# Folding the completion semaphore of the relative-bias scratch store into the y-store semaphore

A Trainium2 kernel in raw Bass, reviewed for correctness before it was run.

## The reference

~~~python
import jax, jax.numpy as jnp
from jax import lax
import numpy as np
D_MODEL = 2048
BATCH = 1
SEQ = 1024
DEPTH = 1
CHUNK = 64
EPS = 1e-6
NEG_INF = -1e30
A_HEADS = 6
A_DK = 128
A_DV = 128
A_QF = A_HEADS * A_DK
A_WIDTH = A_HEADS * A_DV
B_HEADS = 5
B_DH = 128
B_WIDTH = B_HEADS * B_DH
B_PREV_CHUNKS = 8
B_BAND = B_PREV_CHUNKS + 1
REL_CLIP = 128
C_HEADS = 5
C_DK = 64
C_DV = 128
C_QK = C_HEADS * C_DK
C_WIDTH = C_HEADS * C_DV
ROPE_BASE = 10000.0
D_MIX = A_WIDTH + B_WIDTH + C_WIDTH
SPLIT_SIZES = (A_QF, A_QF, A_WIDTH, A_WIDTH,
               B_WIDTH, B_WIDTH, B_WIDTH, B_WIDTH,
               C_QK, C_QK, C_WIDTH, C_WIDTH)
D_IN = 2 * A_QF + 2 * A_WIDTH + 4 * B_WIDTH + 2 * C_QK + 2 * C_WIDTH
kernel_name = "hybrid_hgrn2_bandattn_retention"
def rmsnorm(x, gain):
    x32 = x.astype(jnp.float32)
    y = x32 * lax.rsqrt(jnp.mean(x32 * x32, axis=-1, keepdims=True) + EPS)
    return (y * gain.astype(jnp.float32)).astype(x.dtype)
def split_columns(t):
    parts, start = [], 0
    for size in SPLIT_SIZES:
        parts.append(t[..., start:start + size])
        start += size
    return parts
def hgrn2_group(q, f_logit, i, lb, gain):
    f32 = jnp.float32
    bsz, s, _ = q.shape
    n = s // CHUNK
    lb = lb.astype(f32)
    z = f_logit.astype(f32)
    log_f = jnp.logaddexp(jnp.log(lb), jnp.log1p(-lb) + jax.nn.log_sigmoid(z))
    k = (1.0 - lb) * jax.nn.sigmoid(-z)
    q = jax.nn.silu(q.astype(f32)) * (A_DK ** -0.5)
    def to_chunks(t, d):
        return t.reshape(bsz, n, CHUNK, A_HEADS, d).transpose(1, 0, 3, 2, 4)
    qc, kc, gc = to_chunks(q, A_DK), to_chunks(k, A_DK), to_chunks(log_f, A_DK)
    vc = to_chunks(i.astype(f32), A_DV)
    causal = jnp.tril(jnp.ones((CHUNK, CHUNK), dtype=bool))
    def step(state, inp):
        qn, kn, vn, gn = inp
        b = jnp.cumsum(gn, axis=2)
        b_last = b[:, :, -1:, :]
        o_inter = jnp.einsum('bhtk,bhkv->bhtv', qn * jnp.exp(b), state)
        diff = b[:, :, :, None, :] - b[:, :, None, :, :]
        decay = jnp.exp(jnp.where(causal[:, :, None], diff, -jnp.inf))
        scores = jnp.einsum('bhtsk,bhsk->bhts', qn[:, :, :, None, :] * decay, kn)
        o = o_inter + jnp.einsum('bhts,bhsv->bhtv', scores, vn)
        new_state = (jnp.exp(b_last[:, :, 0, :])[..., None] * state
                     + jnp.einsum('bhsk,bhsv->bhkv', kn * jnp.exp(b_last - b), vn))
        return new_state, o
    s0 = jnp.zeros((bsz, A_HEADS, A_DK, A_DV), f32)
    _, o = lax.scan(step, s0, (qc, kc, vc, gc))
    o = o * lax.rsqrt(jnp.mean(o * o, axis=-1, keepdims=True) + EPS) * gain.astype(f32)
    return o.transpose(1, 0, 3, 2, 4).reshape(bsz, s, A_WIDTH)
def band_attention_group(q, k, v, rel_bias):
    f32 = jnp.float32
    bsz, s, _ = q.shape
    n = s // CHUNK
    def to_chunks(t):
        return t.reshape(bsz, n, CHUNK, B_HEADS, B_DH).transpose(0, 3, 1, 2, 4)
    qc, kc, vc = to_chunks(q), to_chunks(k), to_chunks(v)
    pad = ((0, 0), (0, 0), (B_PREV_CHUNKS, 0), (0, 0), (0, 0))
    band_idx = jnp.arange(n)[:, None] + jnp.arange(B_BAND)[None, :]
    k_band = jnp.pad(kc, pad)[:, :, band_idx].reshape(bsz, B_HEADS, n, B_BAND * CHUNK, B_DH)
    v_band = jnp.pad(vc, pad)[:, :, band_idx].reshape(bsz, B_HEADS, n, B_BAND * CHUNK, B_DH)
    q_pos = jnp.arange(CHUNK)
    k_pos = jnp.arange(B_BAND * CHUNK) - B_PREV_CHUNKS * CHUNK
    rel = q_pos[:, None] - k_pos[None, :]
    bias = rel_bias[:, jnp.clip(rel, -REL_CLIP, REL_CLIP) + REL_CLIP].astype(f32)
    valid = (jnp.arange(n)[:, None] + jnp.arange(B_BAND * CHUNK)[None, :] // CHUNK) >= B_PREV_CHUNKS
    scores = jnp.einsum('bhnqd,bhnkd->bhnqk', qc, k_band, preferred_element_type=f32)
    scores = scores * (B_DH ** -0.5) + bias[None, :, None]
    scores = jnp.where(valid[None, None, :, None, :], scores, NEG_INF)
    p = jax.nn.softmax(scores, axis=-1)
    o = jnp.einsum('bhnqk,bhnkd->bhnqd', p.astype(v_band.dtype), v_band, preferred_element_type=f32)
    return o.transpose(0, 2, 3, 1, 4).reshape(bsz, s, B_WIDTH)
def apply_rotary(t, cos, sin):
    t1, t2 = t[..., :C_DK // 2], t[..., C_DK // 2:]
    c, s = cos[None, :, None, :], sin[None, :, None, :]
    return jnp.concatenate([t1 * c - t2 * s, t1 * s + t2 * c], axis=-1)
def retention_group(q, k, v, cos, sin):
    f32 = jnp.float32
    bsz, s, _ = q.shape
    n = s // CHUNK
    q = apply_rotary(q.astype(f32).reshape(bsz, s, C_HEADS, C_DK), cos, sin)
    k = apply_rotary(k.astype(f32).reshape(bsz, s, C_HEADS, C_DK), cos, sin) * (C_DK ** -0.5)
    def to_chunks(t, d):
        return t.reshape(bsz, n, CHUNK, C_HEADS, d).transpose(0, 3, 1, 2, 4)
    qc, kc = to_chunks(q, C_DK), to_chunks(k, C_DK)
    vc = to_chunks(v.astype(f32).reshape(bsz, s, C_HEADS, C_DV), C_DV)
    log_gamma = jnp.log1p(-jnp.exp2(-5.0 - jnp.arange(C_HEADS, dtype=f32)))
    pos = jnp.arange(CHUNK, dtype=f32)
    rel = pos[:, None] - pos[None, :]
    decay_mask = jnp.where(rel >= 0, jnp.exp(log_gamma[:, None, None] * jnp.maximum(rel, 0.0)), 0.0)
    scores = jnp.einsum('bhnik,bhnjk->bhnij', qc, kc) * decay_mask[None, :, None]
    o_intra = jnp.einsum('bhnij,bhnjv->bhniv', scores, vc)
    k_dec = kc * jnp.exp(log_gamma[:, None] * (CHUNK - 1 - pos)[None, :])[None, :, None, :, None]
    d_state = jnp.einsum('bhnjk,bhnjv->bhnkv', k_dec, vc)
    chunk_decay = jnp.exp(log_gamma * CHUNK)[None, :, None, None]
    def step(state, ds):
        return chunk_decay * state + ds, state
    s0 = jnp.zeros((bsz, C_HEADS, C_DK, C_DV), f32)
    _, prev_state = lax.scan(step, s0, d_state.transpose(2, 0, 1, 3, 4))
    prev_state = prev_state.transpose(1, 2, 0, 3, 4)
    q_dec = qc * jnp.exp(log_gamma[:, None] * (pos + 1.0)[None, :])[None, :, None, :, None]
    o = o_intra + jnp.einsum('bhnik,bhnkv->bhniv', q_dec, prev_state)
    o = o * lax.rsqrt(jnp.mean(o * o, axis=-1, keepdims=True) + EPS)
    return o.transpose(0, 2, 3, 1, 4).reshape(bsz, s, C_WIDTH)
def hybrid_layer(x, w_in, norm_gain, lb, hgrn_gain, rel_bias, w_out, cos, sin):
    h = rmsnorm(x, norm_gain)
    proj = jnp.einsum('bsd,de->bse', h, w_in)
    aq, af, ai, ag, bq, bk, bv, bg, cq, ck, cv, cg = split_columns(proj)
    ya = hgrn2_group(aq, af, ai, lb, hgrn_gain).astype(x.dtype) * jax.nn.silu(ag)
    yb = band_attention_group(bq, bk, bv, rel_bias).astype(x.dtype) * jax.nn.silu(bg)
    yc = retention_group(cq, ck, cv, cos, sin).astype(x.dtype) * jax.nn.silu(cg)
    y = jnp.concatenate([ya, yb, yc], axis=-1)
    return x + jnp.einsum('bse,ed->bsd', y, w_out)
def setup_inputs(seed: int = 0) -> dict:
    key = jax.random.key(seed)
    ks = jax.random.split(key, 8)
    x = jax.random.normal(ks[0], (BATCH, SEQ, D_MODEL), jnp.float32)
    w_in = jax.random.normal(ks[1], (DEPTH, D_MODEL, D_IN), jnp.float32) * D_MODEL ** -0.5
    norm_gain = 1.0 + 0.05 * jax.random.normal(ks[2], (DEPTH, D_MODEL), jnp.float32)
    lb_logits = 0.5 * jax.random.normal(ks[3], (DEPTH, A_QF), jnp.float32)
    hgrn_norm_gain = 1.0 + 0.05 * jax.random.normal(ks[4], (DEPTH, A_DV), jnp.float32)
    rel_bias = 0.1 * jax.random.normal(ks[5], (DEPTH, B_HEADS, 2 * REL_CLIP + 1), jnp.float32)
    w_out = jax.random.normal(ks[6], (DEPTH, D_MIX, D_MODEL), jnp.float32) * D_MIX ** -0.5
    final_gain = 1.0 + 0.05 * jax.random.normal(ks[7], (D_MODEL,), jnp.float32)
    return {"x": x, "w_in": w_in, "norm_gain": norm_gain, "lb_logits": lb_logits,
            "hgrn_norm_gain": hgrn_norm_gain, "rel_bias": rel_bias, "w_out": w_out,
            "final_gain": final_gain}
def reference(x, w_in, norm_gain, lb_logits, hgrn_norm_gain, rel_bias, w_out, final_gain):
    s = x.shape[1]
    lb_all = jnp.cumsum(jax.nn.softmax(lb_logits.astype(jnp.float32), axis=0), axis=0)
    lb_all = lb_all - lb_all[0:1]
    inv_freq = ROPE_BASE ** (-jnp.linspace(0.0, 1.0, C_DK // 2, dtype=jnp.float32))
    ang = jnp.arange(s, dtype=jnp.float32)[:, None] * inv_freq[None, :]
    cos, sin = jnp.cos(ang), jnp.sin(ang)
    for layer in range(DEPTH):
        x = hybrid_layer(x, w_in[layer], norm_gain[layer], lb_all[layer], hgrn_norm_gain[layer],
                         rel_bias[layer], w_out[layer], cos, sin)
    return rmsnorm(x, final_gain)
_drawn_inputs = setup_inputs
def setup_inputs(seed=0):
    import zlib
    import numpy as np
    out = dict(_drawn_inputs(seed))
    spreads = {}
    factors = {'hgrn_norm_gain': 3.414, 'rel_bias': 29.628}
    for name, (base, spread) in spreads.items():
        noise = np.random.default_rng([zlib.crc32(name.encode()), seed]).standard_normal(out[name].shape)
        drawn = base * np.exp(spread * noise) if base else spread * noise
        out[name] = __import__('jax').numpy.asarray(drawn.astype(out[name].dtype))
    for name, factor in factors.items():
        out[name] = (out[name] * factor).astype(out[name].dtype)
    return out
~~~

## The kernel before

This version passed the check below.

Parts that the change does not touch are left out, as marked.

~~~python
from contextlib import ExitStack
import numpy as np
import concourse.bass as bass
from concourse import mybir
F32 = mybir.dt.float32
F32R = mybir.dt.float32r
I8 = mybir.dt.int8
ALU = mybir.AluOpType
ACT = mybir.ActivationFunctionType
AX_X = mybir.AxisListType.X
P = 128
D_MODEL, SEQ = 2048, 1024
KB = D_MODEL // P
GRAN = 4
NG = KB // GRAN
BLK = SEQ // P
HALF = 512
EPS = 1e-6
NEG_INF = -1e30
SAFE = 40.0
A_HEADS, A_DK = 6, 128
B_HEADS, B_DH, B_BAND = 5, 128, 5
C_HEADS, C_DK = 5, 64
REL = 2 * 128 + 1
BAND = B_BAND * P
A0, B0, C0 = 0, A_HEADS, A_HEADS + B_HEADS
UNITS = A_HEADS + B_HEADS + C_HEADS
TA, TB = 0, 4 * A_HEADS
TC = TB + 4 * B_HEADS
TO = TC + 3 * C_HEADS
TILES = TO + D_MODEL // P
LEVELS = [64, 32, 16, 8, 4, 2, 1]
NL = len(LEVELS)
# ... lines 34 to 36 left out
M0_B, M1_B = A_HEADS * A_M0, A_HEADS * A_M1
M0_C, M1_C = M0_B + B_HEADS * B_M0, M1_B + B_HEADS * B_M1
M0_O = M0_C + C_HEADS * C_M0
def shape_tables():
# ... lines 41 to 56 left out
    cos = np.tile(np.cos(ang).astype(np.float32).T, (4, 1))
    sin = np.tile(np.sin(ang).astype(np.float32).T, (4, 1))
# ... lines 59 to 68 left out
def build(nc, xT, w, gain, lbl, hgain, relb, fgain, ident_d, level_d, start_d, swap_d, rot_d, dec_d, outT):
    y_dram = nc.dram_tensor("y_scratch", (UNITS, P, SEQ), F32, kind="Internal").ap()
    rel_dram = nc.dram_tensor("rel_scratch", (B_HEADS, BAND + P), F32, kind="Internal").ap()
    with ExitStack() as ctx:
        def sb(name, shape, dt=F32):
            return ctx.enter_context(nc.sbuf_tensor(name, shape, dt))
        def sem(name):
            return ctx.enter_context(nc.semaphore(name))
# ... lines 77 to 80 left out
        w_lo = [sb(f"w_lo{q}", [P, GRAN, P], F32R) for q in range(NG)]
        arena = sb("arena", [P, 16, SEQ])
        rstd = sb("rstd", [P, SEQ])
        ident = sb("ident", [P, P])
# ... lines 85 to 97 left out
        def arr(n):
            return arena[:, n, :]
        relrow = arena[0:B_HEADS, 7, 0:REL]
        level_f32 = arena[:, 8, 0:NL * P].rearrange("p (l t) -> p l t", l=NL)
        start_f32 = arena[:, 9, 0:HALF]
        def blocks(n):
            return arena[:, n, :].rearrange("p (c t) -> p c t", c=BLK)
        T1, T2, T3, GATE, VT, V, Y = range(7)
        Q, K, B, LV0, LV1, SC, ST, KDT, QE = range(7, 16)
        BQ, BK, BP0, BP1, BT0, BT1, BIAS = range(7, 14)
        CQK, CK, CQD, CSC, CST, CKT, CCOS, CSIN, CDEC = range(7, 16)
        LV = [LV0, LV1]
        bias = arena[:, BIAS, 0:BAND]
        BP, BT = [BP0, BP1], [BT0, BT1]
        swap = arena[:, CDEC, 512:512 + P]
        dec = arena[:, CDEC, 0:2 * P + 2]
        scan_mask = sb("scan_mask", [P, HALF], I8)
        prj = [ctx.enter_context(nc.psum_tensor(f"prj{n}", [P, SEQ], F32)) for n in range(2)]
        mix = [ctx.enter_context(nc.psum_tensor(f"mix{n}", [P, SEQ], F32)) for n in range(2)]
        def mixb(n):
            return mix[n][:, :].rearrange("p (c t) -> p c t", c=BLK)
        const_in = sem("const_in")
        gain_in = sem("gain_in")
        x_in = [sem(f"x_in{n}") for n in range(4)]
        w_in = [sem(f"w_in{n}") for n in range(NG)]
        w_hi_done = sem("w_hi_done")
        w_split = sem("w_split")
        w_used = sem("w_used")
        tile_evicted = sem("tile_evicted")
        filled = [sem("mix0_filled"), sem("mix1_filled")]
        drained = [sem("mix0_drained"), sem("mix1_drained")]
        h_hi = sem("h_hi")
        ones_ready = sem("ones_ready")
        h_lo = sem("h_lo")
        sq_ready = sem("sq_ready")
        sq_used = sem("sq_used")
        start_dve = sem("start_dve")
        lb_exp = sem("lb_exp")
        masks_ready = sem("masks_ready")
        rms_log = sem("rms_log")
        rstd_ready = sem("rstd_ready")
        rel_wide = sem("rel_wide")
        rel_out = sem("rel_out")
        silu_clamped = sem("silu_clamped")
        silu_exp = sem("silu_exp")
        silu_log = sem("silu_log")
        silu_sig = sem("silu_sig")
        silu_done = sem("silu_done")
        z_ready = sem("z_ready")
        z_clamped = sem("z_clamped")
        z_exp = sem("z_exp")
        z_log = sem("z_log")
        z_sig = sem("z_sig")
        z_loglb = sem("z_loglb")
        z_under = sem("z_under")
        z_sum = sem("z_sum")
        logf_ready = sem("logf_ready")
        b_ready = sem("b_ready")
        k_ready = sem("k_ready")
        lb_copied = sem("lb_copied")
        lv_diff = sem("lv_diff")
        lv_exp = sem("lv_exp")
        lv_ready = sem("lv_ready")
        qe_exp = sem("qe_exp")
        qe_ready = sem("qe_ready")
        kd_diff = sem("kd_diff")
        kd_exp = sem("kd_exp")
        kd_ready = sem("kd_ready")
        end_ready = sem("end_ready")
        state_ready = sem("state_ready")
        osq_ready = sem("osq_ready")
        orms_ready = sem("orms_ready")
        y_ready = sem("y_ready")
        y_stored = sem("y_stored")
        bias_in = sem("bias_in")
        bias_ready = sem("bias_ready")
        p_max = sem("p_max")
        p_exp = sem("p_exp")
        p_inv = sem("p_inv")
        p_ready = sem("p_ready")
        ctab_in = sem("ctab_in")
# ... lines 179 to 190 left out
        out_stored = sem("out_stored")
        block = ctx.enter_context(nc.Block())
        XS = [T1, T2, T3, GATE]
        SQ = [VT, V]
        YS = [12, 13, 14, 15]
        @block.sync
        def _(sp):
            def load_x(d):
                if d >= 4:
                    sp.wait_ge(h_lo, d - 3)
                    sp.wait_ge(sq_ready, d - 3)
                sp.dma_start(arr(XS[d % 4]), xT[d]).then_inc(x_in[d % 4], 16)
            def load_w(g, first=False):
                for q in range(NG):
                    if not first:
                        sp.wait_ge(w_split, g * NG + (q + 1 - NG))
                    sp.dma_start(w_raw[q][:], w[g, :, q]).then_inc(w_in[q], 16)
            sp.dma_start(gain_sb[:], gain).then_inc(gain_in, 16)
            load_x(0)
            load_x(1)
            load_w(0, first=True)
            for d in range(2, 4):
                load_x(d)
            sp.dma_start(ident[:], ident_d).then_inc(const_in, 16)
            sp.dma_start(level_f32, level_d).then_inc(const_in, 16)
            sp.dma_start(start_f32, start_d).then_inc(const_in, 16)
            sp.dma_start(fgain_sb[:], fgain).then_inc(const_in, 16)
            sp.dma_start(hgain_sb[:], hgain).then_inc(const_in, 16)
            sp.dma_start(lb_all[:, 3, :], lbl).then_inc(const_in, 16)
            sp.dma_start(relrow, relb).then_inc(const_in, 16)
            for d in range(4, KB):
                load_x(d)
            with sp.Fori(1, TILES) as g:
                load_w(g)
            for c in range(KB):
                sp.wait_ge(out_ready, c + 1)
                sp.dma_start(outT[c], arr(c)).then_inc(out_stored, 16)
            sp.wait_ge(out_stored, 16 * KB)
            sp.wait_ge(y_stored, 16 * UNITS)
            sp.wait_ge(rel_out, 16)
        @block.gpsimd
        def _(pool):
            nc.gpsimd.memset(ones[:], 1.0).then_inc(ones_ready, 1)
            nc.gpsimd.memset(eps_sb[:], EPS).then_inc(ones_ready, 1)
            pool.wait_ge(ones_ready, 1)
            def split(g, first=False):
                for q in range(NG):
                    pool.wait_ge(w_in[q], 16 * g + 16)
                    if not first:
                        pool.wait_ge(w_used, g * NG + (q + 1 - NG))
                    nc.gpsimd.tensor_tensor(w_hi[q][:], w_raw[q][:],
                                            ones[:, None, :].to_broadcast([P, GRAN, P]),
                                            ALU.mult).then_inc(w_hi_done, 1)
                    pool.wait_ge(w_hi_done, g * NG + q + 1)
                    nc.gpsimd.tensor_tensor(w_lo[q][:], w_raw[q][:], w_hi[q][:].bitcast(F32),
                                            ALU.subtract).then_inc(w_split, 1)
            split(0, first=True)
            with pool.Fori(1, TILES) as g:
                split(g)
        @block.tensor
        def _(pe):
            def nothing():
                pass
            def project(g, pair, free, stages, before=None):
                if free is not None:
                    pe.wait_ge(tile_evicted, free)
                for q in range(NG):
                    pe.wait_ge(w_split, g * NG + q + 1)
                    for kk in range(GRAN):
                        k = q * GRAN + kk
                        if before:
                            before(k)
                        for wt, mv in ((w_hi, mv_hi), (w_hi, mv_lo), (w_lo, mv_hi)):
                            for half in range(2):
                                cols = slice(half * HALF, half * HALF + HALF)
                                last = nc.tensor.matmul(
                                    prj[pair][:, cols], wt[q][:, kk, :], mv[:, k, cols],
                                    start=(k == 0 and wt is w_hi and mv is mv_hi),
# ... lines 269 to 404 left out
            def c_state(i):
                def stage():
                    pe.wait_ge(drained[1], M1_C + C_M1 * i + 1)
                    fill(0, M0_C + C_M0 * i + 2)
                    kt = arena[:, CKT, 0:BLK * C_DK].rearrange("p (c k) -> p c k", c=BLK)
                    for c in range(BLK - 1):
                        last = nc.tensor.matmul(mixb(0)[0:C_DK, c, :], kt[:, c, :],
# ... lines 412 to 481 left out
            b_unit(0, a_late(A_HEADS - 1))
            with pe.Fori(1, B_HEADS) as i:
                b_unit(i, b_late(i - 1))
            project(TC, 0, TC - 1, b_late(B_HEADS - 1)[0:4])
            b_visit(B_HEADS - 1, 8)()
            b_visit(B_HEADS - 1, 9)()
            project(TC + 1, 1, TC, [nothing, c_swap(0), nothing, nothing])
            project(TC + 2, 0, TC + 1, [c_vtr_k(0), c_scores(0), c_state(0), nothing])
# ... lines 490 to 507 left out
                project(TO + 2 * j, 1, TO + 2 * j - 1,
                        [nothing, lambda: square_sum(2 * j - 1), nothing, nothing])
                project(TO + 2 * j + 1, 0, TO + 2 * j,
                        [nothing, lambda: square_sum(2 * j), nothing, nothing])
            square_sum(KB - 1, last_one=True)
        @block.scalar
        def _(act):
            def exp(out, src, **kw):
                return nc.scalar.activation(out, src, ACT.Exp, **kw)
            def ln(out, src, **kw):
                return nc.scalar.activation(out, src, ACT.Ln, **kw)
            def inv_rms(src, dst, count, log_done):
                act.wait_ge(ones_ready, 2)
                ln(dst, src, scale=1.0 / count, bias=eps_sb[:, 0:1]).then_inc(*log_done[0:2])
                act.wait_ge(log_done[0], log_done[2])
                return exp(dst, dst, scale=-0.5)
            def sigmoid(m):
                act.wait_ge(silu_clamped, m + 1)
                exp(arr(T2), arr(T2), scale=-1.0).then_inc(silu_exp, 1)
                act.wait_ge(silu_exp, m + 1)
                ln(arr(T2), arr(T2), bias=1.0).then_inc(silu_log, 1)
                act.wait_ge(silu_log, m + 1)
                exp(arr(T2), arr(T2), scale=-1.0).then_inc(silu_sig, 1)
            def copy_v(fills):
                act.wait_ge(filled[0], fills)
                nc.scalar.activation(arr(V), mix[0][:], ACT.Copy).then_inc(drained[0], 1)
            def store_y(u):
                act.wait_ge(y_ready, u + 1)
                act.dma_start(y_dram[u], arr(Y)).then_inc(y_stored, 16)
            nc.scalar.preload_act_table_set("natural_log_exp_and_others")
            for d in range(KB):
                act.wait_ge(x_in[d % 4], 16 * (d // 4 + 1))
                if d >= 2:
                    act.wait_ge(sq_used, d - 1)
                nc.scalar.activation(arr(SQ[d % 2]), arr(XS[d % 4]), ACT.Square).then_inc(sq_ready, 1)
            act.wait_ge(start_dve, 1)
            exp(lb_all[:, 0, :], lb_all[:, 0, :]).then_inc(lb_exp, 1)
            act.wait_ge(rel_wide, 2)
            act.dma_start(rel_dram, arena[0:B_HEADS, Y, 0:BAND + P]).then_inc(rel_out, 16)
            act.wait_ge(sq_used, KB)
            inv_rms(mix[0][:], rstd[:], D_MODEL, (rms_log, 1, 1)).then_inc(rstd_ready, 1)
            def a_unit(u):
                act.wait_ge(z_clamped, u + 1)
                exp(arr(T2), arr(T2), scale=-1.0).then_inc(z_exp, 1)
                act.wait_ge(z_exp, u + 1)
                ln(arr(T3), arr(T2), bias=1.0).then_inc(z_log, 1)
                act.wait_ge(lb_copied, u + 1)
                ln(arr(B), arr(T2), scale=lb_now[:, 0, :], bias=1.0).then_inc(z_loglb, 1)
                act.wait_ge(z_log, u + 1)
                exp(arr(K), arr(T3), scale=-1.0).then_inc(z_sig, 1)
                sigmoid(2 * u)
                act.wait_ge(b_ready, 2 * u + 2)
                exp(arr(QE), arr(B)).then_inc(qe_exp, 1)
                exp(end_dec[:, :], blocks(B)[:, :, P - 1]).then_inc(end_ready, 1)
                act.wait_ge(kd_diff, u + 1)
                exp(arr(T3), arr(T3)).then_inc(kd_exp, 1)
                for n in range(NL):
                    if n == NL - 1:
                        sigmoid(2 * u + 1)
                    act.wait_ge(lv_diff, 2 * (NL * u + n + 1))
                    exp(arr(LV[n % 2]), arr(LV[n % 2])).then_inc(lv_exp, 1)
                act.wait_ge(filled[1], A_M1 * u + 5)
                nc.scalar.activation(arr(KDT), mix[1][:], ACT.Copy).then_inc(drained[1], 1)
                copy_v(A_M0 * u + 5)
                norm(u, 2 * u + 2, 0, A_M0 * u + 6, 1, A_M1 * u + 7)
                store_y(u)
            def norm(m, gate, n_o, o_fills, n_ss, ss_fills):
                act.wait_ge(silu_done, gate)
                act.wait_ge(filled[n_o], o_fills)
                nc.scalar.activation(arr(T2), mix[n_o][:], ACT.Square).then_inc(osq_ready, 1)
                act.wait_ge(filled[n_ss], ss_fills)
                inv_rms(mix[n_ss][:], arr(T1), P, (drained[n_ss], 1, ss_fills)).then_inc(orms_ready, 1)
            with act.Fori(0, A_HEADS) as u:
                a_unit(u)
            def b_unit(i):
                act.wait_ge(drained[0], M0_B + B_M0 * i)
                act.dma_start(bias, bass.AP(tensor=rel_dram.tensor, offset=i * (BAND + P),
                                            ap=[[1, P], [1, BAND]])).then_inc(bias_in, 16)
                copy_v(M0_B + B_M0 * i + 1)
                for n in range(BLK + 2):
                    if n == 5:
                        sigmoid(2 * A_HEADS + i)
                    if n < BLK:
                        width = min(n + 1, B_BAND) * P
                        act.wait_ge(p_max, BLK * i + n + 1)
                        exp(arr(BP[n % 2])[:, 0:width], arr(BP[n % 2])[:, 0:width],
                            bias=row_max[:, n % 2, :], accum_out=row_sum[:, n % 2, :]).then_inc(p_exp, 1)
                    if 1 <= n <= BLK:
                        width = min(n, B_BAND) * P
                        act.wait_ge(filled[1], M1_B + B_M1 * i + 2 * n - 1)
                        nc.scalar.activation(arr(BT[(n - 1) % 2])[:, 0:width], mix[1][:, 0:width],
                                             ACT.Copy).then_inc(drained[1], 1)
                store_y(B0 + i)
            act.wait_ge(rel_out, 16)
            with act.Fori(0, B_HEADS) as i:
                b_unit(i)
            def c_unit(i):
                act.wait_ge(c_rot, i + 1)
                nc.scalar.activation(arena[0:C_DK, CK, :], arena[C_DK:P, CQK, :], ACT.Copy,
                                     scale=C_DK ** -0.5).then_inc(c_k, 1)
                copy_v(M0_C + C_M0 * i + 2)
                sigmoid(2 * A_HEADS + B_HEADS + i)
                norm(A_HEADS + i, 2 * A_HEADS + B_HEADS + i + 1, 1, M1_C + C_M1 * i + 3, 0, M0_C + C_M0 * i + 4)
                store_y(C0 + i)
            act.wait_ge(p_ready, BLK * B_HEADS)
            act.dma_start(arr(CCOS), rot_d[0]).then_inc(ctab_in, 16)
            act.dma_start(arr(CSIN), rot_d[1]).then_inc(ctab_in, 16)
            act.dma_start(swap, swap_d).then_inc(ctab_in, 16)
            with act.Fori(0, C_HEADS) as i:
                act.wait_ge(y_ready, C0 + i)
                act.dma_start(dec, dec_d[i]).then_inc(cdec_in, 16)
                c_unit(i)
            act.wait_ge(y_stored, 16 * UNITS)
            for d in range(KB):
                if d >= 4:
                    act.wait_ge(yl_lo, d - 3)
                act.dma_start(arr(YS[d % 4]), y_dram[d]).then_inc(yl_in[d % 4], 16)
            for c in range(YS[0]):
                act.dma_start(arr(c), xT[c]).then_inc(xr_in[0], 16)
            act.wait_ge(yl_lo, KB)
            for c in range(YS[0], KB):
                act.dma_start(arr(c), xT[c]).then_inc(xr_in[1], 16)
            def square(c):
                act.wait_ge(tile_evicted, TO + c + 1)
                act.wait_ge(sq_used, KB + c)
                nc.scalar.activation(rstd[:], arr(c), ACT.Square).then_inc(sq_ready, 1)
            with act.Fori(0, KB) as c:
                square(c)
            act.wait_ge(sq_used, 2 * KB)
            inv_rms(mix[0][:], rstd[:], D_MODEL, (fin_log, 1, 1)).then_inc(fin_rstd, 1)
        @block.vector
        def _(dve):
            tt = nc.vector.tensor_tensor
            ts = nc.vector.tensor_scalar
            stt = nc.vector.scalar_tensor_tensor
            def evict(g, pair, dst):
                dve.wait_ge(w_used, NG * g + NG)
                return tt(arr(dst), prj[pair][:], rstd[:], ALU.mult)
            def silu_evict(g, pair, m):
                evict(g, pair, T1).then_inc(tile_evicted, 1)
                dve.wait_ge(tile_evicted, g + 1)
                ts(arr(T2), arr(T1), -SAFE, None, ALU.max).then_inc(silu_clamped, 1)
            def silu_finish(m, dst, scale):
                dve.wait_ge(silu_sig, m + 1)
                stt(out=arr(dst), in0=arr(T1), scalar=scale, in1=arr(T2), op0=ALU.mult,
                    op1=ALU.mult).then_inc(silu_done, 1)
            def states(m, n, rows, st, fills, decay):
                dve.wait_ge(filled[n], fills)
                for c in range(BLK - 1):
                    cur = blocks(st)[0:rows, c + 1, :]
                    inc = mixb(n)[0:rows, c, :]
                    if c == 0:
                        new = nc.vector.tensor_copy(cur, inc)
                    else:
                        dve.wait_ge(state_ready, (BLK - 2) * m + c)
                        new = stt(out=cur, in0=blocks(st)[0:rows, c, :], scalar=decay(c), in1=inc,
                                  op0=ALU.mult, op1=ALU.add)
                    if c < BLK - 2:
                        new.then_inc(state_ready, 1)
                    else:
                        new.then_inc(drained[n], 1)
            dve.wait_ge(gain_in, 16)
            for d in range(KB):
                dve.wait_ge(x_in[d % 4], 16 * (d // 4 + 1))
                ts(mv_hi[:, d, :], arr(XS[d % 4]), gain_sb[:, d:d + 1], None,
                   ALU.mult).then_inc(h_hi, 1)
                dve.wait_ge(h_hi, d + 1)
                stt(out=mv_lo[:, d, :], in0=arr(XS[d % 4]), scalar=gain_sb[:, d:d + 1],
                    in1=mv_hi[:, d, :].bitcast(F32), op0=ALU.mult, op1=ALU.subtract).then_inc(h_lo, 1)
            dve.wait_ge(const_in, 112)
            nc.vector.tensor_copy(level[:], level_f32).then_inc(masks_ready, 1)
            nc.vector.tensor_copy(scan_mask[:], start_f32).then_inc(masks_ready, 1)
            dve.wait_ge(masks_ready, 2)
            tt(lb_all[:, 0, :], lb_all[:, 3, :], lb_all[:, 3, :], ALU.subtract).then_inc(start_dve, 1)
            nc.vector.tensor_copy(arena[0:B_HEADS, Y, 0:REL - 2], relrow[:, 1:REL - 1]).then_inc(rel_wide, 1)
            nc.vector.tensor_copy(arena[0:B_HEADS, Y, REL - 2:BAND + P],
                                  relrow[:, REL - 1:REL].to_broadcast([B_HEADS, BAND + P - REL + 2])
                                  ).then_inc(rel_wide, 1)
            dve.wait_ge(lb_exp, 1)
            nc.vector.reciprocal(lb_all[:, 1, :], lb_all[:, 0, :]).then_inc(start_dve, 1)
            dve.wait_ge(start_dve, 2)
            tt(lb_all[:, 2, :], lb_all[:, 0, :], lb_all[:, 1, :], ALU.mult).then_inc(start_dve, 1)
            dve.wait_ge(start_dve, 3)
            tt(lb_all[:, 0, :], lb_all[:, 2, :], lb_all[:, 2, :], ALU.subtract).then_inc(start_dve, 1)
            dve.wait_ge(start_dve, 4)
            ts(lb_all[:, 1, :], lb_all[:, 0, :], -1.0, 1.0, ALU.mult, ALU.add).then_inc(start_dve, 1)
            ts(lb_all[:, 2, :], lb_all[:, 0, :], 0.0, None, ALU.is_equal).then_inc(start_dve, 1)
            dve.wait_ge(start_dve, 6)
            dve.wait_ge(rel_out, 16)
            dve.wait_ge(rstd_ready, 1)
            def lv_view(n, size):
                return arr(n).rearrange("p (a h t) -> p a h t", h=2, t=size)
            def lv_diff_of(u, n):
                size = LEVELS[n]
                if n >= 2:
                    m = n % 2
                    dve.wait_ge(filled[m], (A_M0 * u + n // 2) if m == 0 else (A_M1 * u + 1 + n // 2))
                b, lv = lv_view(B, size), lv_view(LV[n % 2], size)
                ref = b[:, :, 0, size - 1:size].to_broadcast([P, SEQ // (2 * size), size])
                tt(lv[:, :, 1, :], b[:, :, 1, :], ref, ALU.subtract).then_inc(lv_diff, 1)
                tt(lv[:, :, 0, :], ref, b[:, :, 0, :], ALU.subtract).then_inc(lv_diff, 1)
            def lv_mult(u, n):
                size = LEVELS[n]
                lv = lv_view(LV[n % 2], size)
                dve.wait_ge(lv_exp, NL * u + n + 1)
                tt(lv[:, :, 1, :], lv[:, :, 1, :], lv_view(Q, size)[:, :, 1, :], ALU.mult).then_inc(lv_ready, 1)
                tt(lv[:, :, 0, :], lv[:, :, 0, :], lv_view(K, size)[:, :, 0, :], ALU.mult).then_inc(lv_ready, 1)
            def lv_drain(u, n):
                m = n % 2
                dve.wait_ge(filled[m], (A_M0 * u + 1 + n // 2) if m == 0 else (A_M1 * u + 2 + n // 2))
                dve.wait_ge(drained[1 - m], (A_M1 * u + 1 + n // 2) if m == 0 else (A_M0 * u + 1 + n // 2))
                nc.vector.memset(wait_pad[:], 0.0)
                nc.vector.copy_predicated(blocks(SC), level[:, n:n + 1, :].to_broadcast([P, BLK, P]),
                                          mixb(m)).then_inc(drained[m], 1)
            def a_unit(u):
                g = 4 * u
                nc.vector.tensor_copy(lb_now[:], lb_all[:, :, bass.ds(u, 1)]).then_inc(lb_copied, 1)
                evict(g, 0, T1).then_inc(tile_evicted, 1)
                dve.wait_ge(tile_evicted, g + 1)
                ts(arr(T2), arr(T1), -SAFE, None, ALU.max).then_inc(z_clamped, 1)
                dve.wait_ge(z_clamped, u + 1)
                ts(arr(T1), arr(T1), SAFE, 0.0, ALU.add, ALU.min).then_inc(z_under, 1)
                dve.wait_ge(z_loglb, u + 1)
                dve.wait_ge(z_under, u + 1)
                dve.wait_ge(lb_copied, u + 1)
                stt(out=arr(T1), in0=arr(T1), scalar=lb_now[:, 2, :], in1=arr(B), op0=ALU.mult,
                    op1=ALU.add).then_inc(z_sum, 1)
# ... lines 735 to 741 left out
                for half in range(2):
                    cols = slice(half * HALF, half * HALF + HALF)
                    nc.vector.tensor_tensor_scan(arr(B)[:, cols], scan_mask[:], arr(T1)[:, cols], 0.0,
                                                 ALU.mult, ALU.add).then_inc(b_ready, 1)
                dve.wait_ge(b_ready, 2 * u + 2)
                dve.wait_ge(k_ready, u + 1)
                ends = blocks(B)[:, :, P - 1:P].to_broadcast([P, BLK, P])
                tt(blocks(T3), ends, blocks(B), ALU.subtract).then_inc(kd_diff, 1)
                silu_evict(g + 1, 1, 2 * u)
                lv_diff_of(u, 0)
                lv_diff_of(u, 1)
                silu_finish(2 * u, Q, A_DK ** -0.5)
                dve.wait_ge(silu_done, 2 * u + 1)
                dve.wait_ge(qe_exp, u + 1)
                tt(arr(QE), arr(QE), arr(Q), ALU.mult).then_inc(qe_ready, 1)
                dve.wait_ge(kd_exp, u + 1)
                tt(arr(T3), arr(T3), arr(K), ALU.mult).then_inc(kd_ready, 1)
                lv_mult(u, 0)
                dve.wait_ge(filled[1], A_M1 * u + 1)
                tt(blocks(SC), mixb(1), ident[:, None, :].to_broadcast([P, BLK, P]),
                   ALU.mult).then_inc(drained[1], 1)
                lv_mult(u, 1)
                evict(g + 2, 0, VT).then_inc(tile_evicted, 1)
                for n in range(NL):
                    if n + 2 < NL:
                        lv_diff_of(u, n + 2)
                    lv_drain(u, n)
                    if n == 3:
                        silu_evict(g + 3, 1, 2 * u + 1)
                    if n + 2 < NL:
                        lv_mult(u, n + 2)
                    if n == 4:
                        silu_finish(2 * u + 1, GATE, 1.0)
                dve.wait_ge(end_ready, u + 1)
                states(u, 1, P, ST, A_M1 * u + 6, lambda c: end_dec[:, c:c + 1])
                finish_y(u, u, 2 * u + 2, 0, A_M0 * u + 6, hgain_sb[:, 0:1])
            def finish_y(u, m, gate, n, o_drain, scale):
                dve.wait_ge(orms_ready, m + 1)
                dve.wait_ge(y_stored, 16 * u)
                stt(out=arr(Y), in0=mix[n][:], scalar=scale, in1=arr(T1), op0=ALU.mult,
                    op1=ALU.mult).then_inc(drained[n], 1)
                dve.wait_ge(drained[n], o_drain)
                dve.wait_ge(silu_done, gate)
                tt(arr(Y), arr(Y), arr(GATE), ALU.mult).then_inc(y_ready, 1)
            with dve.Fori(0, A_HEADS) as u:
                a_unit(u)
            def b_block(i, p):
                nk = min(p + 1, B_BAND)
                w, m = nk * P, p % 2
                dve.wait_ge(filled[0], M0_B + B_M0 * i + 2 + p)
                if p >= 2:
                    dve.wait_ge(filled[1], M1_B + B_M1 * i + 2 * p - 3)
                stt(out=arr(BP[m])[:, 0:w], in0=mix[0][:, 0:w], scalar=B_DH ** -0.5,
                    in1=bias[:, 0:w][:, ::-1], op0=ALU.mult, op1=ALU.add).then_inc(drained[0], 1)
                dve.wait_ge(drained[0], M0_B + B_M0 * i + 2 + p)
                nc.vector.tensor_reduce(row_max[:, m, :], arr(BP[m])[:, 0:w], AX_X, ALU.max,
                                        negate=True).then_inc(p_max, 1)
                dve.wait_ge(p_exp, BLK * i + p + 1)
                nc.vector.reciprocal(row_inv[:, m, :], row_sum[:, m, :]).then_inc(p_inv, 1)
                dve.wait_ge(p_inv, BLK * i + p + 1)
                ts(arr(BP[m])[:, 0:w], arr(BP[m])[:, 0:w], row_inv[:, m, :], None,
                   ALU.mult).then_inc(p_ready, 1)
            def b_out(i, p):
                dve.wait_ge(filled[1], M1_B + B_M1 * i + 2 * p + 2)
                nc.vector.tensor_copy(blocks(Y)[:, p, :], mixb(1)[:, 5, :]).then_inc(drained[1], 1)
            def b_unit(i):
                g = TB + 4 * i
                for j, dst in enumerate((BQ, BK)):
                    evict(g + j, j, dst).then_inc(tile_evicted, 1)
                dve.wait_ge(bias_in, 16 * i + 16)
                nc.vector.memset(bias[0:P // 2, 0:P // 2], NEG_INF).then_inc(bias_ready, 1)
                nc.vector.memset(bias[P // 2:P, BAND - P // 2:BAND], NEG_INF).then_inc(bias_ready, 1)
                evict(g + 2, 0, VT).then_inc(tile_evicted, 1)
                dve.wait_ge(bias_ready, 2 * i + 2)
                dve.wait_ge(y_stored, 16 * (B0 + i))
                for n in range(BLK + 2):
                    if n >= 2:
                        b_out(i, n - 2)
                    if n < BLK:
                        b_block(i, n)
                    if n == 4:
                        silu_evict(g + 3, 1, 2 * A_HEADS + i)
                silu_finish(2 * A_HEADS + i, GATE, 1.0)
                dve.wait_ge(silu_done, 2 * A_HEADS + i + 1)
                dve.wait_ge(drained[1], M1_B + B_M1 * (i + 1))
                tt(arr(Y), arr(Y), arr(GATE), ALU.mult).then_inc(y_ready, 1)
            with dve.Fori(0, B_HEADS) as i:
                b_unit(i)
            def c_unit(i):
                g = TC + 3 * i
                heads = A_HEADS + i
                evict(g, 0, T1).then_inc(tile_evicted, 1)
                dve.wait_ge(tile_evicted, g + 1)
                tt(arr(T2), arr(T1), arr(CCOS), ALU.mult).then_inc(c_cos, 1)
                dve.wait_ge(filled[0], M0_C + C_M0 * i + 1)
                tt(arr(T3), mix[0][:], arr(CSIN), ALU.mult).then_inc(drained[0], 1)
                dve.wait_ge(c_cos, i + 1)
                dve.wait_ge(drained[0], M0_C + C_M0 * i + 1)
                tt(arr(CQK), arr(T2), arr(T3), ALU.add).then_inc(c_rot, 1)
                dve.wait_ge(c_rot, i + 1)
                dve.wait_ge(cdec_in, 16 * i + 16)
                tt(blocks(CQD)[0:C_DK], blocks(CQK)[0:C_DK],
                   dec[0:C_DK, None, P:2 * P].to_broadcast([C_DK, BLK, P]), ALU.mult).then_inc(c_qd, 1)
                evict(g + 1, 1, VT).then_inc(tile_evicted, 1)
                dve.wait_ge(filled[1], M1_C + C_M1 * i + 1)
                ts(arena[:, CKT, 0:BLK * C_DK].rearrange("p (c k) -> p c k", c=BLK),
                   mixb(1)[:, :, C_DK:P], dec[:, 2 * P:2 * P + 1], C_DK ** -0.5, ALU.mult,
                   ALU.mult).then_inc(drained[1], 1)
                dve.wait_ge(filled[1], M1_C + C_M1 * i + 2)
                tt(blocks(CSC), mixb(1), dec[:, None, 0:P].to_broadcast([P, BLK, P]),
                   ALU.mult).then_inc(drained[1], 1)
                states(heads, 0, C_DK, CST, M0_C + C_M0 * i + 3,
                       lambda c: dec[0:C_DK, 2 * P + 1:2 * P + 2])
                m = 2 * A_HEADS + B_HEADS + i
                silu_evict(g + 2, 0, m)
                silu_finish(m, GATE, 1.0)
# ... lines 858 to 880 left out
def layouts(x, w_in, norm_gain, lb_logits, hgrn_norm_gain, rel_bias, w_out, final_gain):
    sizes = [A_HEADS * A_DK] * 4 + [B_HEADS * B_DH] * 4 + [C_HEADS * C_DK] * 2 + [C_HEADS * P] * 2
    at = np.concatenate([[0], np.cumsum(sizes)])
    aq, af, ai, ag, bq, bk, bv, bg, cq, ck, cv, cg = [int(n) for n in at[:-1]]
    cols = []
    for h in range(A_HEADS):
        cols += [np.arange(s + P * h, s + P * h + P) for s in (af, aq, ai, ag)]
    for h in range(B_HEADS):
        cols += [np.arange(s + P * h, s + P * h + P) for s in (bq, bk, bv, bg)]
    for h in range(C_HEADS):
# ... lines 891 to 902 left out
def kernel(**inputs):
# ... lines 904 to 908 left out
    args = [nc.dram_tensor(f"in_{name}", a.shape, mybir.dt.from_np(a.dtype), kind="ExternalInput").ap()
            for name, a in arrays.items()]
    out = nc.dram_tensor("outT", (KB, P, SEQ), F32, kind="ExternalOutput").ap()
# ... lines 912 to 916 left out
~~~

## The change

The one-time store of the widened relative-bias rows to `rel_dram` and the sixteen per-unit stores of `Y` to `y_dram` all leave from the Activation queue, one after another. The change lets them share `y_stored`, so `rel_out` can be dropped. The bias store becomes the first 16 counts, and every later threshold on `y_stored` moves up by 16. The Activation engine's own wait before the band-attention loop goes away, because the Vector engine already waits for that store before any unit starts.

~~~diff
--- before.py
+++ after.py
@@ -136,9 +136,8 @@
         masks_ready = sem("masks_ready")
         rms_log = sem("rms_log")
         rstd_ready = sem("rstd_ready")
         rel_wide = sem("rel_wide")
-        rel_out = sem("rel_out")
         silu_clamped = sem("silu_clamped")
         silu_exp = sem("silu_exp")
         silu_log = sem("silu_log")
         silu_sig = sem("silu_sig")
@@ -225,10 +224,9 @@
             for c in range(KB):
                 sp.wait_ge(out_ready, c + 1)
                 sp.dma_start(outT[c], arr(c)).then_inc(out_stored, 16)
             sp.wait_ge(out_stored, 16 * KB)
-            sp.wait_ge(y_stored, 16 * UNITS)
-            sp.wait_ge(rel_out, 16)
+            sp.wait_ge(y_stored, 16 * UNITS + 16)
         @block.gpsimd
         def _(pool):
             nc.gpsimd.memset(ones[:], 1.0).then_inc(ones_ready, 1)
             nc.gpsimd.memset(eps_sb[:], EPS).then_inc(ones_ready, 1)
@@ -542,9 +540,9 @@
                 nc.scalar.activation(arr(SQ[d % 2]), arr(XS[d % 4]), ACT.Square).then_inc(sq_ready, 1)
             act.wait_ge(start_dve, 1)
             exp(lb_all[:, 0, :], lb_all[:, 0, :]).then_inc(lb_exp, 1)
             act.wait_ge(rel_wide, 2)
-            act.dma_start(rel_dram, arena[0:B_HEADS, Y, 0:BAND + P]).then_inc(rel_out, 16)
+            act.dma_start(rel_dram, arena[0:B_HEADS, Y, 0:BAND + P]).then_inc(y_stored, 16)
             act.wait_ge(sq_used, KB)
             inv_rms(mix[0][:], rstd[:], D_MODEL, (rms_log, 1, 1)).then_inc(rstd_ready, 1)
             def a_unit(u):
                 act.wait_ge(z_clamped, u + 1)
@@ -597,9 +595,8 @@
                         act.wait_ge(filled[1], M1_B + B_M1 * i + 2 * n - 1)
                         nc.scalar.activation(arr(BT[(n - 1) % 2])[:, 0:width], mix[1][:, 0:width],
                                              ACT.Copy).then_inc(drained[1], 1)
                 store_y(B0 + i)
-            act.wait_ge(rel_out, 16)
             with act.Fori(0, B_HEADS) as i:
                 b_unit(i)
             def c_unit(i):
                 act.wait_ge(c_rot, i + 1)
@@ -616,9 +613,9 @@
             with act.Fori(0, C_HEADS) as i:
                 act.wait_ge(y_ready, C0 + i)
                 act.dma_start(dec, dec_d[i]).then_inc(cdec_in, 16)
                 c_unit(i)
-            act.wait_ge(y_stored, 16 * UNITS)
+            act.wait_ge(y_stored, 16 * UNITS + 16)
             for d in range(KB):
                 if d >= 4:
                     act.wait_ge(yl_lo, d - 3)
                 act.dma_start(arr(YS[d % 4]), y_dram[d]).then_inc(yl_in[d % 4], 16)
@@ -692,9 +689,9 @@
             dve.wait_ge(start_dve, 4)
             ts(lb_all[:, 1, :], lb_all[:, 0, :], -1.0, 1.0, ALU.mult, ALU.add).then_inc(start_dve, 1)
             ts(lb_all[:, 2, :], lb_all[:, 0, :], 0.0, None, ALU.is_equal).then_inc(start_dve, 1)
             dve.wait_ge(start_dve, 6)
-            dve.wait_ge(rel_out, 16)
+            dve.wait_ge(y_stored, 16)
             dve.wait_ge(rstd_ready, 1)
             def lv_view(n, size):
                 return arr(n).rearrange("p (a h t) -> p a h t", h=2, t=size)
             def lv_diff_of(u, n):
@@ -776,9 +773,9 @@
                 states(u, 1, P, ST, A_M1 * u + 6, lambda c: end_dec[:, c:c + 1])
                 finish_y(u, u, 2 * u + 2, 0, A_M0 * u + 6, hgain_sb[:, 0:1])
             def finish_y(u, m, gate, n, o_drain, scale):
                 dve.wait_ge(orms_ready, m + 1)
-                dve.wait_ge(y_stored, 16 * u)
+                dve.wait_ge(y_stored, 16 * u + 16)
                 stt(out=arr(Y), in0=mix[n][:], scalar=scale, in1=arr(T1), op0=ALU.mult,
                     op1=ALU.mult).then_inc(drained[n], 1)
                 dve.wait_ge(drained[n], o_drain)
                 dve.wait_ge(silu_done, gate)
@@ -812,9 +809,9 @@
                 nc.vector.memset(bias[0:P // 2, 0:P // 2], NEG_INF).then_inc(bias_ready, 1)
                 nc.vector.memset(bias[P // 2:P, BAND - P // 2:BAND], NEG_INF).then_inc(bias_ready, 1)
                 evict(g + 2, 0, VT).then_inc(tile_evicted, 1)
                 dve.wait_ge(bias_ready, 2 * i + 2)
-                dve.wait_ge(y_stored, 16 * (B0 + i))
+                dve.wait_ge(y_stored, 16 * (B0 + i) + 16)
                 for n in range(BLK + 2):
                     if n >= 2:
                         b_out(i, n - 2)
                     if n < BLK:
~~~

## The check

The check is the build for the chip, then a run in the instruction-level simulator with its race detector on. The run must end, and the outputs must be finite and agree with the reference within bounds. The ways it can end:

A. it passes
B. a data race: two accesses to the same memory (SBUF, PSUM or DRAM) that nothing orders, a PSUM bank conflict among them
C. a semaphore race: a wait that different increments can meet, or an increment or clear that is not ordered with a wait and can change what the wait sees
D. deadlock or hang: instructions wait on each other for ever, whether the build finds the cycle, the simulator stops, or the run times out
E. NaN or inf turns up in an output or on the way
F. wrong values: finite, but they differ from the reference by more than the check allows
G. a read of memory that was never written or still holds another tile's data, or an access out of bounds
H. the build refuses the kernel: no space, an operand or instruction that the hardware rules do not allow, or a check of the builder such as low-precision accumulation
I. the chip stops the program with an error

## The review, before the run

**Increments of `y_stored`.** There are 17 DMAs of 16 each. One is `act.dma_start(rel_dram, ...)`. The others are `store_y(u)` for u = 0..15 (6 A, 5 B, 5 C). The total is 272, and `16 * UNITS + 16` is 272. Both final waits, on sync and on scalar, match it.

**Can two of these DMAs be in flight on the one semaphore?** The Trainium skill's page "DMA: Bandwidth & Descriptors" warns that partial completions of a later DMA can then satisfy a wait meant for an earlier one. The 5-partition bias store makes this worth tracing.
- Vector passes `dve.wait_ge(y_stored, 16)` before `a_unit(0)`.
- `store_y(0)` is issued only after `act.wait_ge(y_ready, u + 1)`, and Vector raises `y_ready` in `finish_y`, later in its program. At the wait for 16, only the bias store can have counted.
- In general `store_y(u)` needs `y_ready` at u+1, and Vector raises that only after waiting for `16 * u + 16`, which is the bias store plus u earlier stores.
- The 17 DMAs are therefore strictly serial, and each threshold is met by exactly one set of increments.

**Thresholds by phase.**
- A, u=0: waits for 16, already reached. u=1: 32, the bias store plus unit 0. u=5: 96.
- B, i=0: `16 * (B0 + i) + 16` = 112 = 16·(1+6). i=4: 176.
- C goes through the same `finish_y`. Its call lies in the omitted lines. The old wait `16 * u` needed u = C0+i to be right, so the new values are 192..256.
- No threshold exceeds what earlier stores supply, so no wait blocks itself.

**Start-up deadlock.** The bias store needs `rel_wide` at 2 and `start_dve` at 1. Vector raises both before it waits on `lb_exp` or `y_stored`. Activation issues `lb_exp` before the store and does not depend on Vector's wait for 16. There is no cycle.

**Removed `act.wait_ge(rel_out, 16)`.** This is the place that deserves the least trust, since `b_unit` reads `rel_dram` by DMA from Activation. The remaining order is transitive.
- The store completes, and Vector passes `dve.wait_ge(y_stored, 16)`.
- Vector then runs `a_unit(0)`, whose `ts(...).then_inc(z_clamped, 1)` is met by `act.wait_ge(z_clamped, u + 1)`.
- Activation goes through six A units before the first bias load, including waits on `y_ready` that follow Vector's own waits on `y_stored`.

The DRAM write is thus ordered before the read through a full-count wait. The accepted version already leans on such chains. For example, `load_x(d)` overwrites an earlier DMA's buffer knowing only `h_lo` and `sq_ready`.

**Reuse of `Y`.** The widened rows sit in `arena[0:B_HEADS, Y]`. The first overwrite is the `stt` in `finish_y(0)`, after Vector has seen 16. Later overwrites wait for the previous store. B writes `Y` in `b_out`, after `16 * (B0 + i) + 16`.

**The bias tile.** The write to slot 13 is still held by `act.wait_ge(drained[0], M0_B + B_M0 * i)`, which is untouched.

**Reading `y_dram` back.** Activation waits for 272 before `yl_in` loads, so the last `store_y` has landed. Leaving the old 256 would have covered only 15 units; it was raised.

**Leftover names.** The definition, the store and all three waits on `rel_out` are gone from the visible code. The omitted parts are stated to be untouched. The hidden tensor code should have no reason to wait on `y_stored`, since it touches neither `Y` nor the scratch. A hidden wait with an old count is the small remaining risk.

**Build.** `16 * u + 16` on a loop register has the same form as the existing `16 * g + 16` and `16 * i + 16`. A semaphore value of 272 is below what `w_in` already reaches (16·75 = 1200).

**Numerics, shapes, PSUM.** No operand, layout or bank changes.

Chances: A 94%, B 2%, C 2%, D 1%, E 0%, F 0.5%, G 0%, H 0.5%, I 0%.

Forecast: A

## The result

The version passed the check.

## Which parts matter

Each of these was run through the same check:

- the change without its part at lines 780 to 816 (from `dve.wait_ge(y_stored, 16 * u)`) of the kernel before: failed with a data race ("RaceCondition: Single-core race (core 0) / WRITE(arena) without proper synchronization with prior op READ(arena) that updates y_stored to 32, but this WRITE only waited on y_stored >= 16. The prior op is SDMA packets on HWDGE queue of Activation (qActDynamicHW) engines 0,1,2,3,4,5,6,7,8,9,10,11,12,13,14,15 (#1 on engine 0). / Prior Instruction I-4155 : ACT DMACopy out=[dt.float32@y_scratch_set:R[Activation_tmp_4153][[1024, 128], [1, 1024]], R64[Activation_bcreg1_lo:Activation_bcreg1_hi]] in=[dt.float32@arena_set+6144:[[16384, 128], [1, 1024]], R64[Activa")

## Why

The merged semaphore works because the stores that count on it are strictly serial and every threshold kept pace with the extra 16. The bias store brings `y_stored` to 16. `store_y(u)` then brings it to 16·u + 32.

**Overwriting `Y` in the A units.** `finish_y` writes `arr(Y)` with an `stt`, while the previous `store_y` may still be reading that slot. The only full-count hold between them is `dve.wait_ge(y_stored, 16 * u + 16)`. For u = 1 it asks for 32, which is the bias store plus `store_y(0)`.

The run without the part at lines 780 to 816 decides this place. With the old `16 * u`, trip u = 1 asks for 16, which the bias store alone supplies. The tool reported "prior op READ(arena) that updates y_stored to 32, but this WRITE only waited on y_stored >= 16". The read starts at `arena_set+6144`, which is slot 6 (6·1024), that is `Y`. The read that raises the count to 32 is `store_y(0)`.

That part also holds the wait in `b_unit`. The old B thresholds start at 96, so the reported 16 does not come from there. The B wait was not left out by itself. By the same count, the old 96 at i = 0 would cover only the bias store and units 0 to 4. Not run.

**One semaphore for 17 DMAs.** `store_y(u)` needs `act.wait_ge(y_ready, u + 1)`. Vector raises that `y_ready` only after it has waited for 16·u + 16. Two of these DMAs are therefore never in flight together, and each full count can come from only one set of stores.

**The wait removed before the band loop.** Activation reads `rel_dram` in `b_unit` without a wait of its own on `y_stored`. Vector passes `dve.wait_ge(y_stored, 16)` before any A unit, and Activation needs Vector's `z_clamped` and `y_ready` in all six. The whole version passed, so the detector accepted this order.

The start-up wait looks redundant for `Y`, because `finish_y` at u = 0 also waits for 16. Leaving it out was not run.

**The final waits.** 16 + 16·16 = 272 is `16 * UNITS + 16`. The old 256 would be met before `store_y(15)` completes. Leaving this part out was not run.

The `finish_y` call for the C units lies in lines left out above. Its argument is inferred from the old wait and from the pass.

## On a chip

The Trainium skill's page "DMA: Bandwidth & Descriptors" says only the full completion count shows that all of a DMA's data has landed, and that in-flight DMAs sharing a semaphore can fill each other's counts. The code keeps these 17 DMAs serial, so that page gives no reason for the chip to differ here. No chip run is shown, so the order and the timing there remain untested.

## The review in hindsight

The forecast was right. The deciding step was "The 17 DMAs are therefore strictly serial, and each threshold is met by exactly one set of increments", backed by thresholds counted per phase. Its "u=1: 32, the bias store plus unit 0" is the very number the run with a part left out turns on: with 16 in its place, the tool reports the race.

One matter of emphasis: the review gave the least trust to the removed `act.wait_ge(rel_out, 16)`. The run shown locates a sensitive place in the raised thresholds at lines 780 to 816, which the review checked but did not mark as the spot where a slip would race. No run tests the order that replaced the removed wait by itself, other than the pass of the whole version.

## What to carry to other kernels

When a DMA is moved onto a semaphore that other DMAs already count on, list every wait on that semaphore and add the new counts to each one that stands for the moved DMA or for a DMA that counts after it. A threshold left behind is met one store too early, and in the run with a part left out the race detector caught it as an overwrite not ordered after the store's read of the buffer. Where a wait counts only some of the DMAs, also check that no later one can be in flight together with those it counts, since partial completions of a later one can fill the count of an earlier one, as the Trainium skill's page "DMA: Bandwidth & Descriptors" states.
